# A change to a kernel

A Trainium2 kernel in raw Bass. Each change is traced through the code before it is run; then its result is given, and at the end why.

## The inputs

From the reference program:

~~~python
D_MODEL = 1024
BATCH = 1
SEQ = 256
DEPTH = 1
GRID_W = 64
CTX_LEN = 256
FNET_DIM = 512
FNET_GROUPS = 4
FNET_GROUP_DIM = FNET_DIM // FNET_GROUPS
HG_DIM = 512
HG_HEADS = 4
HG_HEAD_DIM = HG_DIM // HG_HEADS
HG_CHUNK = 16
D_FF = 2816
CONV_K = 3
N_MOD = 6
EPS = 1e-6
OFF_FNET = 0
OFF_Q = OFF_FNET + FNET_DIM
OFF_FF = OFF_Q + HG_DIM
OFF_FB = OFF_FF + HG_DIM
OFF_I = OFF_FB + HG_DIM
OFF_G = OFF_I + HG_DIM
OFF_GA = OFF_G + HG_DIM
OFF_GB = OFF_GA + D_MODEL
IN_DIM = OFF_GB + D_MODEL
N_MEM = 256
MIX_WIDTH = D_MODEL
POOL_WIDTH = MIX_WIDTH // 2
POOL_GROUPS = 4
POOL_GROUP_DIM = POOL_WIDTH // POOL_GROUPS
POOL_WINDOWS = (2, 4, 8, 16)
GLA_VALUE_WIDTH = MIX_WIDTH - POOL_WIDTH
GLA_KEY_WIDTH = GLA_VALUE_WIDTH // 2
GLA_HEADS = 4
GLA_DK = GLA_KEY_WIDTH // GLA_HEADS
GLA_DV = GLA_VALUE_WIDTH // GLA_HEADS
GLA_GATE_RANK = 16
GLA_GATE_NORMALIZER = 16.0
GLA_CHUNK = 64
OFF_Q_2 = POOL_WIDTH
OFF_K = OFF_Q_2 + GLA_KEY_WIDTH
OFF_V = OFF_K + GLA_KEY_WIDTH
def setup_inputs(seed=0):
    out = dict(first_inputs(seed))
    for name, value in second_inputs(seed + 1).items():
        if name != "x":
            out[name + "_2"] = value
    return out
def setup_inputs(seed=0):
    import zlib
    import numpy as np
    out = dict(_drawn_inputs(seed))
    spreads = {}
    factors = {'ctx': 3.802,
     'c_ctx': 3.253,
     'hg_lb': 8.0,
     'hg_onorm_g': 3.762,
     'ffn_conv_b': 7.614,
     'gk_b_2': 3.334,
     'gla_norm_w_2': 2.92,
     'norm_xattn_w_2': 8.0,
     'norm_mem_w_2': 6.968,
     'ffn_conv_b_2': 45.449,
     'norm_ffn_w_2': 8.0}
    for name, (base, spread) in spreads.items():
        noise = np.random.default_rng([zlib.crc32(name.encode()), seed]).standard_normal(out[name].shape)
        drawn = base * np.exp(spread * noise) if base else spread * noise
        out[name] = jnp.asarray(drawn.astype(out[name].dtype))
    for name, factor in factors.items():
        out[name] = (out[name] * factor).astype(out[name].dtype)
    return out
~~~

## The kernel

This version passes the check below. Parts that the changes do not touch are left out, as marked.

~~~python
import numpy as np
import concourse.bass as bass
from concourse import mybir
from contextlib import ExitStack
F32 = mybir.dt.float32
F32R = mybir.dt.float32r
U8 = mybir.dt.uint8
ALU = mybir.AluOpType
ACT = mybir.ActivationFunctionType
AX = mybir.AxisListType.X
KT = 8
L = 256
NFF = 22
RAW = 4
# ... lines 15 to 21 stand in the diff
VOFF = {}
_at = 0
for _n, _w in VEC:
    VOFF[_n] = _at
# ... lines 26 to 33 left out
class Queues:
    def __init__(self):
        self.ops = {e: [] for e in ("sync", "pe", "act", "dve", "pool")}
        self.count = {}
        self.marks = []
    def op(self, engine, fn, *after, signal=True):
        waits = {}
        def add(t):
            if t is None:
                return
            if isinstance(t, list):
                for x in t:
                    add(x)
            else:
                waits[t[0]] = max(waits.get(t[0], 0), t[1])
# ... lines 49 to 54 left out
        self.ops[engine].append((waits, fn, (engine, 1) if signal else None))
        return token
    def mark(self, name):
        self.marks.append((name, len(self.ops["pe"])))
    def dma(self, engine, sem, out, src, *after):
        self.count[sem] = self.count.get(sem, 0) + 16
        self.op(engine, lambda e: e.dma_start(out, src), *after, signal=False)
        waits, fn, _ = self.ops[engine][-1]
        self.ops[engine][-1] = (waits, fn, (sem, 16))
        return (sem, self.count[sem])
    def run(self, engine, eng, sems):
        seen = {}
        for waits, fn, inc in self.ops[engine]:
            for s, v in sorted(waits.items()):
                if seen.get(s, 0) < v:
                    eng.wait_ge(sems[s], v)
# ... lines 71 to 76 left out
        self.bufs, self.n, self.last = bufs, 0, [[] for _ in bufs]
    def take(self):
        i = self.n % len(self.bufs)
        self.n += 1
        last = self.last[i]
        assert last is not None, "a buffer is taken before it is given back"
        self.last[i] = None
        return i, self.bufs[i], last
    def give(self, i, *tokens):
        self.last[i] = list(tokens)
# ... lines 87 to 93 left out
    def load_more(self, upto=None):
        while self.plan is not None and self.loaded < (len(self.plan) if upto is None else upto):
            j = self.loaded
            if j >= RAW and j - RAW not in self.raw_free:
                return
            name, n, k0, k1, _ = self.plan[j]
            self.tok_load[j] = self.q.dma(
                "sync", f"w{j % RAW}", self.raw[:, j % RAW, 0:(k1 - k0) * 128],
                self.dram[name][n, :, k0 * 128:k1 * 128], self.raw_free.get(j - RAW))
            self.loaded += 1
# ... lines 104 to 127 left out
    def use(self, name, n, k0=0, k1=None, where="pool"):
        k1 = WEIGHTS[name][0] if k1 is None else k1
        i = len(self.used)
        self.used.append((name, n, k0, k1, where))
        if self.plan is None:
            z = self.hi[:, 0, :].rearrange("p (k n) -> p k n", k=8)
            return i, z, z, [], []
        assert self.plan[i] == self.used[i]
        self.load_more()
        self.split_more()
        s = self.hl_index[i] % HL
        hi = self.hi[:, s, :].rearrange("p (k n) -> p k n", k=8)
        lo = self.lo[:, s, :].rearrange("p (k n) -> p k n", k=8)
        return i, hi, lo, [self.tok_split[i][0]], [self.tok_split[i][1]]
# ... lines 142 to 145 left out
def emit(q, W, D, M, banks):
    op = q.op
    lin_ring = Ring(banks[0:4])
    aux_ring = Ring(banks[4:8])
    sq_ring = Ring([M["sq"][:, i, :] for i in range(2)])
    ht_ring = Ring([M["ht"][:, i, :] for i in range(2)])
    rs_ring = Ring([M["rstd"][:, :]])
    vec, ident, ones, cst = M["vec"], M["ident"], M["ones"], M["cst"]
    xT = M["xT"]
    def col(name, i=0, n=1):
        return vec[:, VOFF[name] + i:VOFF[name] + i + n]
    def pe(fn, *after, signal=False):
        return op("pe", fn, *after, signal=signal)
    def mm(out, lhsT, rhs, start, stop, *after, signal=False, share=False):
        return op("pe", lambda e: e.matmul(out, lhsT, rhs, start=start, stop=stop, skip_group_check=share),
                  *after, signal=signal)
    def act(out, in_, func, *after, **kw):
        return op("act", lambda e: e.activation(out, in_, func, **kw), *after)
    def tt(out, a, b, alu, *after, eng="dve"):
        return op(eng, lambda e: e.tensor_tensor(out, a, b, alu), *after)
    def ts(out, a, s1, s2, o1, o2, *after, eng="dve"):
        if o2 is None:
            return op(eng, lambda e: e.tensor_scalar(out, a, s1, None, o1), *after)
        return op(eng, lambda e: e.tensor_scalar(out, a, s1, s2, o1, o2), *after)
    def stt(out, a, s, b, o1, o2, *after):
        return op("dve", lambda e: e.scalar_tensor_tensor(out=out, in0=a, scalar=s, in1=b, op0=o1, op1=o2),
                  *after)
    def copy(out, a, *after, eng="dve"):
        return op(eng, lambda e: e.tensor_copy(out, a), *after)
    def memset(ap, v, *after, eng="dve"):
        return op(eng, lambda e: e.memset(ap, v), *after)
    def halves(hi, lo, src, *after, eng="dve", src2=None):
        a = act(hi, src, ACT.Copy, *after)
        b = tt(lo, src if src2 is None else src2, hi.bitcast(F32), ALU.subtract, a, *after, eng=eng)
        return [a, b]
    def lin(name, n, ps, xh, xl, x_tok, bank_free, k0=0, k1=None, first=True, last=True, where="pool"):
        k1 = WEIGHTS[name][0] if k1 is None else k1
        i, wh, wl, t_hi, t_lo = W.use(name, n, k0, k1, where)
        for k in range(k0, k1):
            a, z = first and k == k0, last and k == k1 - 1
            mm(ps, wh[:, k - k0, :], xh(k), a, False, t_hi, x_tok(k)[:1], bank_free if a else None)
            mm(ps, wl[:, k - k0, :], xh(k), False, False, t_lo)
# ... lines 188 to 196 stand in the diff
                ps = banks_[m // 2][:, (m % 2) * 256:(m % 2) * 256 + 256]
                for k4 in range(4):
                    k = 4 * half + k4
                    first, last = k == 0, k == KT - 1
                    mm(ps, xh(k, m), wh[:, k4, :], first and m % 2 == 0, False, t_hi, x_tok(k),
                       frees[m // 2] if first else None, share=True)
                    mm(ps, xh(k, m), wl[:, k4, :], False, False, t_lo, share=True)
                    t = mm(ps, xl(k, m), wh[:, k4, :], False, last, signal=m == count - 1 and k4 == 3, share=True)
            W.done(i, t)
        return t
    class Stats:
        def __init__(self, count, n):
            self.b, self.ps, self.free = aux_ring.take()
            self.count, self.n, self.i = count, n, 0
        def add(self, src, *after):
            s, sq, free = sq_ring.take()
            t = act(sq[:, 0:self.n], src, ACT.Square, free, *after)
            self.i += 1
            last = self.i == self.count
            m = mm(self.ps[:, 0:self.n], ones[:, :], sq[:, 0:self.n], self.i == 1, last, t, t_ones,
                   self.free if self.i == 1 else None, signal=True)
            sq_ring.give(s, m)
            self.t = m
            return t
        def add2(self, src, src2, after, after2):
            s, sq, free = sq_ring.take()
            act(sq[:, 0:L], src, ACT.Square, free, after)
            t = act(sq[:, L:2 * L], src2, ACT.Square, after2)
            self.i += 1
# ... lines 226 to 233 stand in the diff
            r, rs, free = rs_ring.take()
            t = act(rs[:, 0:self.n], self.ps[:, 0:self.n], ACT.Sqrt, self.t, t_cst, free,
                    scale=scale, bias=cst[:, eps_col:eps_col + 1])
            aux_ring.give(self.b, t)
            t = op("dve", lambda e: e.reciprocal(rs[:, 0:self.n], rs[:, 0:self.n]), t)
            return r, rs[:, 0:self.n], t
    def rcol_at(rs, t_rs, out):
        b, ps, free = aux_ring.take()
        for m in range(2):
            t = pe(lambda e, m=m: e.transpose(ps[:, m * 128:m * 128 + 128], rs[:, m * 128:m * 128 + 128], ident[:, :]),
                   t_rs, t_id, free, signal=True)
        t_misc["rcol"] = copy(out, ps[:, 0:256:128], t)
        aux_ring.give(b, t_misc["rcol"])
    t_misc = {}
    t_cb = []
    mod, amul = M["mod"], M["amul"]
    cb, cbx, junk, ada_buf = M["cb"], M["cbx"], M["junk"], M["ada_buf"]
    slot_free = {}
    def ada_load(engine, j, slot):
        t_misc["load", j] = (slot, q.dma(engine, f"a{slot}", ada_buf[:, slot, :], D["adaT"][j, :, :],
                                         slot_free.get(slot)))
    def ada_sum(j, who, out, c_rows, *after):
        slot, t = t_misc["load", j]
        t = op("dve", lambda e: e.tensor_tensor_reduce(out, ada_buf[:, slot, :], c_rows, 1.0, 0.0, ALU.mult,
# ... lines 258 to 285 stand in the diff
        if j >= end:
            return
        ada_at[0] += 1
        slot = t_misc["load", j][0]
        t = ada_sum(j, 0, ada_buf[:, slot, :], cb[:, :])
        if j + 2 < end:
            ada_load("sync", j + 2, slot)
        t_misc["ada"] = t
        if j % 8 == 7:
            t_misc["mod", j // 8] = tt(mod[:, j - 7:j + 1, 0], mod[:, j - 7:j + 1, 0], col("ada_b", j - 7, 8),
# ... lines 296 to 314 stand in the diff
    t_cst = memset(cst[:, 1:2], 1.0)
    def lb(h):
# ... lines 317 to 386 stand in the diff
    a0, a1 = col("hg_lb", 0, 4), col("hg_lb", 4, 4)
    t = tt(lbs[:, 0:4], a0, a1, ALU.max, t_vec)
    t0 = tt(lbs[:, 4:8], a0, lbs[:, 0:4], ALU.subtract, t)
    t1 = tt(lbs[:, 8:12], a1, lbs[:, 0:4], ALU.subtract, t)
    t = act(lbs[:, 4:12], lbs[:, 4:12], ACT.Exp, t0, t1)
    t2 = tt(lbs[:, 0:4], lbs[:, 4:8], lbs[:, 8:12], ALU.add, t, t1)
    t2 = op("dve", lambda e: e.reciprocal(lbs[:, 0:4], lbs[:, 0:4]), t2)
    t2 = tt(lbs[:, 12:16], lbs[:, 4:8], lbs[:, 0:4], ALU.mult, t2)
# ... lines 395 to 401 stand in the diff
        return hcl[:, k, 0:L]
    def ht_(k):
        return hc_tok[k]
    q.mark("w_in")
    f, kk, V = M["f"], M["kk"], M["V"]
    t_f = {}
    for j in range(8):
        d, h = j // 4, j % 4
        b, ps, free = lin_ring.take()
        t = lin("w_in", IN_FF + j, ps[:, :], lambda k: hch[:, k, :], lambda k: hcl[:, k, :], ht_, free)
        s, sg, fs = sq_ring.take()
# ... lines 413 to 419 stand in the diff
        ada_step()
    t_k = t_f[1, 3]
    for n in range(2):
        (ba, pa, fa), (bb, pb, fb) = lin_ring.take(), lin_ring.take()
        t = lin_tok("w_in_t", 2 + n, [pa, pb], lambda k, m: hch[:, k, m * 128:m * 128 + 128],
                    lambda k, m: hcl[:, k, m * 128:m * 128 + 128], ht_, [fa, fb])
        for i, (b, ps) in enumerate(((ba, pa), (bb, pb))):
            t_V = act(V[:, 2 * i:2 * i + 2, n * 256:n * 256 + 256], ps[:, :].rearrange("p (m n) -> p m n", m=2),
                      ACT.Copy, t)
            lin_ring.give(b, t_V)
# ... lines 430 to 436 stand in the diff
        op("dve", lambda e, h=h: e.tensor_tensor_scan(
            suf[:, 0, h, 254::-1], f[:, 1, 0, h, 255:0:-1], one255, 1.0, ALU.mult, ALU.mult), t_f[0, h], t_one)
        t_suf = op("dve", lambda e, h=h: e.tensor_tensor_scan(
            suf[:, 1, h, 1:256], f[:, 1, 1, h, 0:255], one255, 1.0, ALU.mult, ALU.mult), t_f[1, h], t_one)
    t_kc = [tt(kk[:, 1, d, :, :], kk[:, 1, d, :, :], suf[:, d, :, :], ALU.mult, t_suf, t_k) for d in range(2)]
    q.mark("q")
    qx, Q2 = M["qx"], M["Q2"]
    for h in range(4):
        b, ps, free = lin_ring.take()
# ... lines 446 to 455 left out
    q.mark("ctxS")
    t_kcT = []
    for d in range(2):
        for s_ in range(2):
            b, ps, free = aux_ring.take()
            for h in range(4):
# ... lines 462 to 468 stand in the diff
    for d in range(2):
        b, ps, free = aux_ring.take()
        for h in range(4):
            for s_ in range(2):
                t = mm(ps[:, h * 128:h * 128 + 128], kcT[:, d, s_, h, :], V[:, 2 + s_, h * 128:h * 128 + 128],
                       s_ == 0, s_ == 1, t_kcT, t_V, free, signal=True)
# ... lines 475 to 477 left out
    gab, Gs, FN, t_gab = M["gab"], M["Gs"], M["FN"], {}
    def fill_gate(j):
        b, ps, free = lin_ring.take()
        t = lin("w_in", IN_GA + j, ps[:, 0:L], hx, hxl, ht_, free)
        t_gab[j] = act(gab[:, j, :], ps[:, 0:L], ACT.Sigmoid, t, t_S0_pe, t_misc["diag"])
        lin_ring.give(b, t_gab[j])
# ... lines 484 to 497 stand in the diff
            + [lambda j=j: fill_gate(j) for j in range(16)])
    def fillers(n):
        for _ in range(n):
            if fill:
                fill.pop(0)()
    A, Tt, mask = M["A"], M["T"], M["mask"]
# ... lines 504 to 518 left out
        b, ps, free = aux_ring.take()
# ... lines 520 to 534 left out
    t_upd, t_tot = [t_Q, t_ks], t_k
    for level in range(7):
        s = 1 << level
        for st_ in range(2):
            b, ps, free = aux_ring.take()
            for h in range(4):
# ... lines 541 to 544 left out
                t_sc = mm(block_cols(out, s, 0), kx[:, 1, h, tile], block_cols(Q2[:, 0, h, tile], s, 0),
                          True, True, signal=h == 3)
# ... lines 547 to 555 left out
        for buf, odd, tx, to in ((Q2[:, 1], 1, T[0], 0), (Q2[:, 0], 0, T[1], 1),
                                 (kx[:, 0], 0, T[0], 1), (kx[:, 1], 1, T[1], 0)):
# ... lines 558 to 562 left out
        t_upd, t_tot = u, tn
    T = tots(7)
    t_A2 = []
    for st_ in range(2):
        b, ps, free = aux_ring.take()
# ... lines 568 to 571 left out
        t_A2.append(copy(A[:, st_, :, (1 - st_) * 128:(1 - st_) * 128 + 128],
                         ps[:, :].rearrange("p (h n) -> p h n", h=4), t, t_kc))
        aux_ring.give(b, t_A2[-1])
    t_Qf = [tt(Q2[:, 1, :, 128:256], Q2[:, 1, :, 128:256], T[0][:, :, 0:1].broadcast_to((128, 4, 128)),
               ALU.mult, t, t_tot, t_upd),
            tt(Q2[:, 0, :, 0:128], Q2[:, 0, :, 0:128], T[1][:, :, 1:2].broadcast_to((128, 4, 128)),
# ... lines 578 to 589 stand in the diff
                t = stt(ht[:, 0:L], ps[:, j * L:j * L + L], gain(h), rs[:, j * L:j * L + L],
                        ALU.mult, ALU.mult, t_rs, free)
                t2 = tt(ht[:, 0:L], ht[:, 0:L], gate(h), ALU.mult, t, gate_tok(h))
# ... lines 593 to 599 stand in the diff
        b, ps, free = aux_ring.take()
        for j in range(2):
            h = 2 * n + j
            o = ps[:, j * L:j * L + L]
            hs = slice(h * 128, h * 128 + 128)
            mm(o, V[:, 0, hs], A[:, 0, h, :], True, False, t_A2, t_pick, free)
            mm(o, V[:, 1, hs], A[:, 1, h, :], False, False)
            mm(o, S0[:, 0, h, :], Q2[:, 1, h, :], False, False, t_Qf, t_S0)
# ... lines 608 to 613 stand in the diff
    dft, PP, fmh, fml = M["dft"], M["PP"], M["fmh"], M["fml"]
    fm_tok = []
    for g in range(4):
        b, ps, free = lin_ring.take()
        for m in range(2):
            t = mm(ps[:, :], FN[:, m, g * 128:g * 128 + 128], dft[:, m * 512:m * 512 + 512], m == 0, m == 1,
                   t_misc["fn", g], t_dft, free, signal=m == 1)
        t = act(PP[:, g, :], ps[:, :], ACT.Copy, t, t_hc_free)
        lin_ring.give(b, t)
        b, ps, free = lin_ring.take()
        mm(ps[:, 0:L], dft[:, 1024:1152], PP[:, g, 0:L], True, False, t, free)
        t = mm(ps[:, 0:L], dft[:, 1152:1280], PP[:, g, L:2 * L], False, True, signal=True)
# ... lines 626 to 631 stand in the diff
    over = [t_o, t_Qf, t_pick, t_A2]
    t_cb[:] = [act(cb[:, :], cb[:, :], ACT.Silu,
                   q.dma("sync", "l_cb2", cb[:, :], D["c_row"].broadcast_to((128, 1024)), over))]
    for slot in (4, 5):
        slot_free[slot] = over
        ada_load("sync", 36 + slot, slot)
    for j in range(8):
        ada_step(48)
        b, ps, free = lin_ring.take()
# ... lines 641 to 648 stand in the diff
        h, ht, free = ht_ring.take()
        t = tt(ht[:, 0:L], ps[:, 0:L], gab[:, 8 + j, :], ALU.mult, t, free, t_gab[8 + j])
        lin_ring.give(b, t)
# ... lines 652 to 658 stand in the diff
            b, ps, free = lin_ring.take()
            for n, (k0, k1) in enumerate(chunks):
                t = lin(name, j, ps[:, 0:L], xh, xl, x_tok, free, k0, k1, n == 0, n == len(chunks) - 1)
            if gate is None:
                t = tt(xT[:, j, :], ps[:, 0:L], xT[:, j, :], ALU.add, t, x_tok_old)
            else:
# ... lines 665 to 681 stand in the diff
        ri, rs, t_rs = st.rsqrt(1.0 / 1024, 0)
        out = []
        for k in range(KT):
            h, ht, free = ht_ring.take()
            t = stt(ht[:, 0:L], xT[:, k, :], gain(k), rs, ALU.mult, ALU.mult, t_rs, toks[k], free, extra)
            if shift is not None:
                t = ts(ht[:, 0:L], ht[:, 0:L], shift(k), None, ALU.add, None, t)
            out.append(halves(dst_hi[:, k, :], dst_lo[:, k, :], ht[:, 0:L], t, dst_free))
            ht_ring.give(h, *out[-1])
        rs_ring.give(ri, t)
        return out, t
    t_pe_now = ("pe", q.count["pe"])
# ... lines 694 to 699 stand in the diff
        g_tok = []
        chain, shut = {}, []
# ... lines 702 to 715 left out
        for i in range(NFF):
            ins = []
            for half in range(2):
# ... lines 719 to 724 left out
                t = act(acc, ps[:, 0:L], ACT.Identity, t, a_free, free0, scale=conv.weight(n, conv.centre),
                        bias=conv.bias(n))
# ... lines 727 to 733 left out
            for tap in conv.others:
                for half, (n, p, z, t, a, acc) in enumerate(ins):
                    dst, src = conv.shifted(acc, z, tap)
# ... lines 737 to 773 left out
    st, x_toks = ffn("up", "down", h2h, h2l, h2_tok, conv, pads, accs, sgs, M["gh"], M["gl"],
                     [t_pe_now, x_toks], lambda j: mod[:, 40 + j, 0:1], t_misc["mod", 5], t_xread)
    q.mark("x2norm")
    ri, rs, t_rs = st.rsqrt(1.0 / 1024, 0)
    st = Stats(KT, L)
    toks = []
# ... lines 780 to 795 left out
    B = M
# ... lines 797 to 806 left out
    gl_, zb, az, lg, cs2 = B["glow"], B["zb"], B["az"], B["lg"], B["cs2"]
    b, ps, free = lin_ring.take()
# ... lines 809 to 811 left out
    b, ps, free = lin_ring.take()
# ... lines 813 to 834 left out
        b, ps, free = lin_ring.take()
# ... lines 836 to 839 left out
        b, ps, free = lin_ring.take()
# ... lines 841 to 850 left out
    pp, V2, rg = B["pp"], B["V2"], B["rg"]
    for g in range(4):
        b, ps, free = lin_ring.take()
# ... lines 854 to 867 left out
        b, ps, free = lin_ring.take()
# ... lines 869 to 878 left out
    def pairs(key, ksl, query, qsl, *after):
        out = []
        for p in range(2):
            b, ps, free = aux_ring.take()
            for i in range(2):
                r = slice(64 * p, 64 * p + 64)
                t = mm(ps[:, i * 128:i * 128 + 128], key[r, i, ksl], query[r, i, qsl], True, True, after, free,
                       signal=i == 1)
# ... lines 887 to 900 left out
    for p, (b, ps, t) in enumerate(pairs(k128, slice(0, 128), q128, slice(0, 128), t_128)):
# ... lines 902 to 904 left out
        b, ps, free = lin_ring.take()
# ... lines 906 to 910 left out
    o_banks = []
    for n in range(2):
        b, ps, free = aux_ring.take()
        for j in range(2):
            h = 2 * n + j
            o = ps[:, j * L:j * L + L]
            hs = slice(h * 128, h * 128 + 128)
# ... lines 918 to 923 stand in the diff
        b, ps, free = lin_ring.take()
        t = mm(ps[:, 0:L], B["poolw"][:, g * 128:g * 128 + 128], pl[:, g, :], True, True, t_pl, t_pw, free,
               signal=True)
        h, ht, free = ht_ring.take()
        t = ts(ht[:, 0:L], ps[:, 0:L], col("pool_scale_2", g), None, ALU.mult, None, t, free)
# ... lines 929 to 936 stand in the diff
    q.mark("xattn")
    t_pe_now = ("pe", q.count["pe"])
    hm_tok, t_xread = norm_halves(st, lambda k: col("norm_xattn_w_2", k), x_toks, hmh, hml, t_pe_now)
    qT, E, PT, oh, ol, sm = B["qT"], B["E"], B["PT"], B["oh"], B["ol"], B["sm"]
# ... lines 941 to 945 left out
    def scores(h):
        b, ps, free = aux_ring.take()
        for s_ in range(2):
# ... lines 949 to 955 left out
        ei, ee, free = e_ring.take()
        for s_ in range(2):
            t_ex = act(ee[:, s_ * L:s_ * L + L], ps[:, s_ * L:s_ * L + L], ACT.Exp, t, free, free4,
                       scale=1.0 / 16, bias=nm[:, s_:s_ + 1], accum_out=su[:, s_:s_ + 1])
        aux_ring.give(b, t_ex)
        t = op("dve", lambda e: e.reciprocal(rc, su), t_ex)
        for s_ in range(2):
            t_pr = ts(ee[:, s_ * L:s_ * L + L], ee[:, s_ * L:s_ * L + L], rc[:, s_:s_ + 1], None, ALU.mult, None, t)
        soft[h] = (ei, ee, t_pr)
    def mix(h):
        ei, ee, t = soft.pop(h)
        b, ps, free = aux_ring.take()
        for m in range(2):
            for s_ in range(2):
                tp = pe(lambda e, o=ps[:, m * L + s_ * 128:m * L + s_ * 128 + 128],
                        i=ee[:, s_ * L + m * 128:s_ * L + m * 128 + 128]: e.transpose(o, i, ident[:, :]),
                        t, free, signal=True)
        e_ring.give(ei, tp)
        pi, pt, free = pt_ring.take()
        t = act(pt, ps[:, :], ACT.Copy, tp, free, free4)
        aux_ring.give(b, t)
        b, ps, free = lin_ring.take()
# ... lines 978 to 984 stand in the diff
        o_tok.extend([pair, pair])
        lin_ring.give(b, *pair)
    t_qT = []
    for h in range(4):
        for i in range(2):
            b, ps, free = lin_ring.take()
# ... lines 991 to 1000 stand in the diff
    q.mark("ffn2n")
    t_pe_now = ("pe", q.count["pe"])
    hf_tok, t_xread = norm_halves(st, lambda k: col("norm_ffn_w_2", k), x_toks, hmh, hml, t_pe_now)
    conv = Conv1()
    st, x_toks = ffn("up2", "down2", hmh, hml, hf_tok, conv, pads, accs, sgs, M["gh"], M["gl"],
                     [t_pe_now, x_toks], None, None, t_xread)
    q.mark("final")
    ri, rs, t_rs = st.rsqrt(1.0 / 1024, 0)
# ... lines 1009 to 1013 left out
def program(nc, D):
    with ExitStack() as ctx:
        def at(name, kb, shape, dt=F32):
            return nc.alloc_sbuf_tensor_at(name, shape, dt, offset=MEM0 + int(kb * 1024))
        M = {}
        def put(name, kb, shape, dt=F32):
            M[name] = at(name, kb, shape, dt)
        put("vec", 0, [128, NVEC])
        put("ident", 3.5, [128, 128])
        put("ones", 4, [128, 128])
# ... lines 1024 to 1030 stand in the diff
        put("sm", 11.75, [128, 32])
        put("xT", 12, [128, 8, L])
        put("kT", 20, [128, 8, L])
        put("vM", 28, [128, 2, 1024])
        put("raw", 36, [128, RAW, 1024])
        put("whi", 52, [128, HL, 1024], F32R)
        put("wlo", 68, [128, HL, 1024], F32R)
        put("sq", 84, [128, 2, 512])
        put("ht", 88, [128, 2, 512])
# ... lines 1040 to 1052 stand in the diff
        put("kk", Z + 48, [128, 2, 2, 4, L])
        put("T", Z + 56, [128, 2048])
        put("mh", Z + 48, [128, 8, L], F32R)
        put("ml", Z + 56, [128, 8, L], F32R)
        put("Q2", Z + 64, [128, 2, 4, L])
# ... lines 1058 to 1065 stand in the diff
        put("cb", Z + 72, [128, 1024])
        put("Gs", Z + 100, [128, 4, L])
        put("FN", Z + 104, [128, 2, 512])
# ... lines 1069 to 1109 left out
        banks = [ctx.enter_context(nc.psum_tensor(f"bank{i}", [128, 512], F32)) for i in range(8)]
# ... lines 1111 to 1115 left out
        _, first = compose(None)
        q, _ = compose(first.used)
        names = sorted({s for ops in q.ops.values() for _, _, inc in ops if inc for s in [inc[0]]})
        sems = {s: ctx.enter_context(nc.semaphore(f"s_{s}")) for s in names}
        block = ctx.enter_context(nc.Block())
        @block.sync
        def _(eng):
            q.run("sync", eng, sems)
        @block.tensor
        def _(eng):
            q.run("pe", eng, sems)
        @block.scalar
        def _(eng):
            q.run("act", eng, sems)
        @block.vector
        def _(eng):
            q.run("dve", eng, sems)
        @block.gpsimd
        def _(eng):
            q.run("pool", eng, sems)
def constants():
# ... lines 1137 to 1141 left out
    scale = 1.0 / np.sqrt(L * 128.0)
# ... lines 1143 to 1151 left out
    mask = np.concatenate(masks, axis=1).astype(np.float32)
# ... lines 1153 to 1155 left out
def kernel(**inputs):
# ... lines 1157 to 1176 left out
    w_in2 = np.concatenate([w2[:, 0:1536], w2[:, 1552:2064], w2[:, 1536:1552],
                            np.zeros((1024, 112), np.float32)], axis=1)
    arrays = {
        "vec": np.ascontiguousarray(np.concatenate([columns(n, w) for n, w in VEC], axis=1)),
        "xT": tokens(x["x"]), "ctxT": tokens(x["ctx"]), "memT": tokens(x["mem_2"]),
# ... lines 1182 to 1187 stand in the diff
        "w_in2_t": blocks_t(w2[:, 1024:1536]), "w_in": blocks(x["w_in"][0]),
        "w_a": blocks(x["w_a"][0]), "w_b": blocks(x["w_b"][0]), "w_out": blocks(x["w_out"][0]),
        "up": blocks(x["ffn_up"][0]), "down": blocks(x["ffn_down"][0]), "w_in2": blocks(w_in2),
# ... lines 1191 to 1195 left out
    D = {n: nc.dram_tensor(f"in_{n}", a.shape, mybir.dt.from_np(a.dtype), kind="ExternalInput").ap()
         for n, a in arrays.items()}
    D["out"] = nc.dram_tensor("out_y", (128, 8, L), F32, kind="ExternalOutput").ap()
# ... lines 1199 to 1202 left out
~~~

## The check

Each version is built for the chip and then run in the instruction-level simulator with its race detector on. The run must end, and the outputs must be finite and agree with the reference within bounds. A version can fail by a data race, a semaphore race, a deadlock, NaN or inf, wrong values, a read of memory that it has not written, or a refusal by the build. The simulator fills memory that was never written with NaN and refuses most reads of bytes that still belong to an earlier tile.

## Change 1, to the kernel above

~~~diff
--- before.py
+++ after.py
@@ -15,7 +15,7 @@
 HL = 4
 MEM0 = 16512
 EPS = 1e-6
-VEC = [("ada_b", 48), ("norm1_g", 8), ("norm2_g", 8), ("final_g", 8),
+VEC = [("c", 8), ("c_ctx", 8), ("ada_b", 48), ("norm1_g", 8), ("norm2_g", 8), ("final_g", 8),
        ("norm_mix_w_2", 8), ("norm_xattn_w_2", 8), ("norm_mem_w_2", 8), ("norm_ffn_w_2", 8),
        ("norm_final_w_2", 8), ("hg_onorm_g", 4), ("gla_norm_w_2", 1), ("hg_lb", 8), ("pool_scale_2", 4),
        ("gk_b_2", 2), ("ffn_conv_b", 44), ("ffn_conv_b_2", 44), ("ffn_conv_w", 396), ("ffn_conv_w_2", 132)]
@@ -188,9 +188,9 @@
             t = mm(ps, wh[:, k - k0, :], xl(k), False, z, x_tok(k), signal=k == k1 - 1)
         W.done(i, t)
         return t
-    def lin_tok(name, n, banks_, xh, xl, x_tok, frees):
+    def lin_tok(name, n, banks_, xh, xl, x_tok, frees, where="pool"):
         for half in range(2):
-            i, wh, wl, t_hi, t_lo = W.use(name, 2 * n + half)
+            i, wh, wl, t_hi, t_lo = W.use(name, 2 * n + half, where=where if half else "pool")
             wh, wl = (w.rearrange("p k n -> p (k n)").rearrange("p (k n) -> p k n", n=256) for w in (wh, wl))
             count = 2 * len(banks_)
             for m in range(count):
@@ -226,8 +226,8 @@
             self.t = mm(self.ps[:, :], ones[:, :], sq[:, :], self.i == 1, self.i == self.count, t, t_ones,
                         self.free if self.i == 1 else None, signal=True)
             sq_ring.give(s, self.t)
-        def rsqrt_to(self, out, scale, eps_col):
-            t = act(out, self.ps[:, 0:self.n], ACT.Sqrt, self.t, t_cst, scale=scale, bias=cst[:, eps_col:eps_col + 1])
+        def rsqrt_to(self, out, scale, eps_col, *free):
+            t = act(out, self.ps[:, 0:self.n], ACT.Sqrt, self.t, t_cst, free, scale=scale, bias=cst[:, eps_col:eps_col + 1])
             aux_ring.give(self.b, t)
             return op("dve", lambda e: e.reciprocal(out, out), t)
         def rsqrt(self, scale, eps_col):
@@ -258,28 +258,11 @@
                                                        ALU.add, mod[:, j, who:who + 1]), t, t_cb, after)
         slot_free[slot] = t
         return t
-    FIRST = [k + 8 * part for k in range(KT) for part in range(2)]
-    first_at = [0, 0]
-    def first_load(engine):
-        i = first_at[0]
-        if i < 16:
-            ada_load(engine, FIRST[i], i % 6)
-            first_at[0] += 1
-    def first_step():
-        i = first_at[1]
-        if i == 16:
-            return
-        first_at[1] += 1
-        j = FIRST[i]
+    def shift_step(j):
         t_misc["junk"] = ada_sum(j, 1, junk[:, :], cbx[:, :], t_misc.get("junk"))
-        t = ada_sum(j, 0, ada_buf[:, i % 6, :], cb[:, :], t_misc["junk"])
-        first_load("sync")
-        if i % 2:
-            k = i // 2
-            t = tt(mod[:, k:k + 9:8, :], mod[:, k:k + 9:8, :],
-                   vec[:, VOFF["ada_b"] + k:VOFF["ada_b"] + k + 9:8].unsqueeze(2).broadcast_to((128, 2, 2)),
-                   ALU.add, t)
-            t_misc["amul", k] = ts(amul[:, k, :], mod[:, k + 8, :], 1.0, col("norm1_g", k), ALU.add, ALU.mult, t)
+        t_misc["shift"] = ada_sum(j, 0, ada_buf[:, j % 6, :], cb[:, :], t_misc["junk"])
+        if j < 2:
+            ada_load("sync", j + 6, j)
     ada_at = [16]
     def ada_step(end=40):
         j = ada_at[0]
@@ -296,19 +279,21 @@
                                        ALU.add, t)
     t_cb0 = q.dma("act", "l_cb", M["cb"][:, :], D["c_row"].broadcast_to((128, 1024)))
     t_cbx0 = q.dma("act", "l_cbx", M["cbx"][:, :], D["cc_row"].broadcast_to((128, 1024)))
-    t_mem = [q.dma("act", f"l_mem{i}", M["memT"][:, 4 * i:4 * i + 4, :], D["memT"][:, 4 * i:4 * i + 4, :])
-             for i in range(2)]
     t_vec = q.dma("sync", "l_vec", vec[:, :], D["vec"])
-    first_load("sync")
-    first_load("sync")
-    W.load_more(2)
-    first_load("sync")
-    first_load("sync")
-    W.load_more()
-    first_load("sync")
-    first_load("sync")
-    t_x = q.dma("sync", "l_x", xT[:, :, :], D["xT"])
-    t_ctx = q.dma("sync", "l_ctx", M["ctxT"][:, :, :], D["ctxT"])
+    ada_sc, cs, arow = M["ada_sc"], M["cs"], M["arow"]
+    t_x, t_ctx, t_sc = [], [], []
+    def scale_load():
+        k = len(t_sc)
+        t_sc.append(q.dma("sync", f"l_sc{k}", ada_sc[:, k, :], D["ada"][k, :, :]))
+    for j in range(6):
+        ada_load("sync", j, j)
+        if j:
+            scale_load()
+        if 1 < j < 4:
+            i = j - 2
+            s = slice(4 * i, 4 * i + 4)
+            t_x.append(q.dma("sync", f"l_x{i}", xT[:, s, :], D["xT"][:, s, :]))
+            t_ctx.append(q.dma("sync", f"l_ctx{i}", M["ctxT"][:, s, :], D["ctxT"][:, s, :]))
     t_id = q.dma("sync", "l_id", ident[:, :], D["ident"])
     t_ones = memset(ones[:, :], 1.0)
     memset(cst[:, 0:1], EPS)
@@ -317,70 +302,77 @@
         return lbs[:, 12 + h:13 + h]
     def omlb(h):
         return lbs[:, 16 + h:17 + h]
+    act(cs[:, :, 0], col("c", 0, 8), ACT.Silu, t_vec)
+    t_cs = act(cs[:, :, 1], col("c_ctx", 0, 8), ACT.Silu, t_vec)
     t_cb.extend([act(v[:, :], v[:, :], ACT.Silu, t) for v, t in ((cb, t_cb0), (cbx, t_cbx0))])
-    q.mark("mem")
-    memT, mnh, mnl = M["memT"], M["mnh"], M["mnl"]
-    st = Stats(KT, L)
-    mn_tok = []
+    q.mark("mod")
+    hch, hcl, ctxT = M["hch"], M["hcl"], M["ctxT"]
+    rows = [lin_ring.take() for _ in range(2)]
+    st_x = Stats(KT, 2 * L)
     for k in range(KT):
-        st.add(memT[:, k, :], t_mem[k // 4])
-        h, ht, free = ht_ring.take()
-        t = act(ht[:, 0:L], memT[:, k, :], ACT.Copy, t_mem[k // 4], t_vec, free, scale=col("norm_mem_w_2", k))
-        mn_tok.append(halves(mnh[:, k, :], mnl[:, k, :], ht[:, 0:L], t, eng="pool"))
-        ht_ring.give(h, *mn_tok[-1])
-    t_mem_read = t
-    rs_mem = M["rs_mem"]
-    first_step()
-    first_step()
-    t_rs_mem = st.rsqrt_to(rs_mem[:, :], 1.0 / 1024, 0)
-    for _ in range(4):
-        first_step()
-    kT, vM = M["kT"], M["vM"]
-    hch, hcl, ctxT = M["hch"], M["hcl"], M["ctxT"]
-    t_kv = []
+        if k == 6:
+            W.load_more()
+        shift_step(k)
+        if k in (2, 3, 4):
+            scale_load()
+        for h in range(2):
+            b, ps, free = rows[h]
+            t_ada = mm(ps[0:2, :], cs[:, k, :], ada_sc[:, k, h * 512:h * 512 + 512], k == 0, k == KT - 1,
+                       t_sc[k], t_cs, free, signal=True)
+        st_x.add2(xT[:, k, :], ctxT[:, k, :], t_x[k // 4], t_ctx[k // 4])
+    for n, (b, ps, free) in enumerate(rows):
+        t_row = act(arow[:, n * 512:n * 512 + 512], ps[0:2, :], ACT.Copy, t_ada)
+        lin_ring.give(b, t_row)
+    ri, rs, t_rs = st_x.rsqrt(1.0 / 1024, 0)
+    b, ps, free = aux_ring.take()
+    for j in range(8):
+        t = pe(lambda e, j=j, ps=ps: e.transpose(ps[:, 2 * j:2 * j + 2], arow[:, j * 128:j * 128 + 128], ident[0:2, 0:2]),
+               t_row, t_id, free, signal=True)
+    t = tt(mod[:, 8:16, :], ps[:, 0:16].rearrange("p (j w) -> p j w", w=2),
+           col("ada_b", 8, 8).unsqueeze(2).broadcast_to((128, 8, 2)), ALU.add, t, t_vec)
+    aux_ring.give(b, t)
+    t_amul = stt(amul[:, :, :], mod[:, 8:16, :], 1.0, col("norm1_g", 0, 8).unsqueeze(2).broadcast_to((128, 8, 2)),
+                 ALU.add, ALU.mult, t)
+    t_shift = tt(mod[:, 0:8, :], mod[:, 0:8, :], col("ada_b", 0, 8).unsqueeze(2).broadcast_to((128, 8, 2)),
+                 ALU.add, t_misc["shift"], t_vec)
     hc_tok = []
-    def hc_step(k):
+    for k in range(KT):
         h, ht, free = ht_ring.take()
         toks = []
         for w, src in enumerate((xT, ctxT)):
             c = slice(w * L, w * L + L)
-            t = stt(ht[:, c], src[:, k, :], amul[:, k, w:w + 1], rs[:, c], ALU.mult, ALU.mult, t_rs,
-                    t_misc["amul", k], free)
-            t = act(ht[:, c], ht[:, c], ACT.Identity, t, bias=mod[:, k, w:w + 1])
-            toks.append(t)
+            t = stt(ht[:, c], src[:, k, :], amul[:, k, w:w + 1], rs[:, c], ALU.mult, ALU.mult, t_rs, t_amul, free)
+            toks.append(act(ht[:, c], ht[:, c], ACT.Identity, t, t_shift, bias=mod[:, k, w:w + 1]))
         hc_tok.append(halves(hch[:, k, :], hcl[:, k, :], ht, toks, eng="pool"))
         ht_ring.give(h, *hc_tok[-1])
-    st_x = Stats(KT, 2 * L)
-    rcol = M["rcol"]
-    for j in range(8):
+    rs_ring.give(ri, t)
+    ada_load("sync", 16, 4)
+    ada_load("sync", 17, 5)
+    memT, mnh, mnl, kT, vM = M["memT"], M["mnh"], M["mnl"], M["kT"], M["vM"]
+    rs_mem, rcol = M["rs_mem"], M["rcol"]
+    mn_tok, t_k0, t_kv = [], [], []
+    def mem_step(k, t_mem, free):
+        if k == 0:
+            t_misc["st"] = Stats(KT, L)
+        t_misc["st"].add(memT[:, k, :], t_mem)
+        h, ht, f_ = ht_ring.take()
+        t = act(ht[:, 0:L], memT[:, k, :], ACT.Copy, t_mem, f_, scale=col("norm_mem_w_2", k))
+        mn_tok.append(halves(mnh[:, k, :], mnl[:, k, :], ht[:, 0:L], t, free))
+        ht_ring.give(h, *mn_tok[-1])
+    def mem_key(j):
         b, ps, free = lin_ring.take()
         t = lin("wk", j, ps[:, 0:L], lambda k: mnh[:, k, :], lambda k: mnl[:, k, :], lambda k: mn_tok[k], free)
-        t_kv.append(act(kT[:, j, :], ps[:, 0:L], ACT.Copy, t))
+        t_k0.append(act(kT[:, j, :], ps[:, 0:L], ACT.Copy, t))
+        lin_ring.give(b, t_k0[-1])
+    def mem_value(n):
+        b, ps, free = lin_ring.take()
+        t = lin_tok("wv", n, [ps], lambda k, m: mnh[:, k, m * 128:m * 128 + 128],
+                    lambda k, m: mnl[:, k, m * 128:m * 128 + 128], lambda k: mn_tok[k], [free])
+        for m in range(2):
+            t_kv.append(act(vM[:, m, n * 256:n * 256 + 256], ps[:, m * 256:m * 256 + 256], ACT.Copy, t, t_misc["rcol"],
+                            scale=rcol[:, m:m + 1]))
         lin_ring.give(b, t_kv[-1])
-        if 1 <= j < 3:
-            for k in range(4 * j - 4, 4 * j):
-                st_x.add2(xT[:, k, :], ctxT[:, k, :], t_x, t_ctx)
-        if j == 0:
-            rcol_at(rs_mem, t_rs_mem, rcol[:, 0:2])
-            t_rcol = t_misc["rcol"]
-        if j == 3:
-            ri, rs, t_rs = st_x.rsqrt(1.0 / 1024, 0)
-        first_step()
-        if j >= 4:
-            hc_step(j - 4)
-    for n in range(4):
-        b, ps, free = lin_ring.take()
-        t_mn_pe = lin_tok("wv", n, [ps], lambda k, m: mnh[:, k, m * 128:m * 128 + 128],
-                          lambda k, m: mnl[:, k, m * 128:m * 128 + 128], lambda k: mn_tok[k], [free])
-        for m in range(2):
-            t = act(vM[:, m, n * 256:n * 256 + 256], ps[:, m * 256:m * 256 + 256], ACT.Copy, t_mn_pe, t_rcol,
-                    scale=rcol[:, m:m + 1])
-        t_kv.append(t)
-        lin_ring.give(b, t)
-        first_step()
-        hc_step(4 + n)
-    rs_ring.give(ri, hc_tok[-1][1])
-    t_msk = q.dma("sync", "l_msk", M["maskf"][:, :], D["mask"], hc_tok[-1], t_misc["junk"])
+    t_msk = q.dma("sync", "l_msk", M["maskf"][:, :], D["mask"], t_ada)
     t_msk = copy(M["mask"][:, :], M["maskf"][:, :], t_msk, eng="pool")
     t_dft = q.dma("sync", "l_dft", M["dft"][:, :], D["dft"])
     lbs = M["lbs"]
@@ -395,7 +387,7 @@
     t_lb = ts(lbs[:, 16:20], lbs[:, 12:16], -1.0, 1.0, ALU.mult, ALU.add, t2)
     ada_load("sync", 16, 4)
     ada_load("sync", 17, 5)
-    t_ctx_read = hc_tok[-1]
+    t_ctx_read = [hc_tok[-1], t_misc["shift"]]
     def hx(k):
         return hch[:, k, 0:L]
     def hxl(k):
@@ -413,7 +405,7 @@
         t = act(sg, ps[:, :], ACT.Sigmoid, t, fs)
         lin_ring.give(b, t)
         t = ts(f[:, :, d, h, :], sg.rearrange("p (w t) -> p w t", w=2), omlb(h), lb(h), ALU.mult, ALU.add,
-               t, t_lb, t_mem_read, t_ctx_read, mn_tok[-1])
+               t, t_lb, t_ctx_read)
         sq_ring.give(s, t)
         t_f[d, h] = ts(kk[:, :, d, h, :], f[:, :, d, h, :], -1.0, 1.0, ALU.mult, ALU.add, t)
         ada_step()
@@ -430,7 +422,7 @@
         for _ in range(4):
             ada_step()
     suf, kcT, S0 = M["suf"], M["kcT"], M["S0"]
-    memset(suf[:, 0, :, 255:256], 1.0, t_mn_pe)
+    memset(suf[:, 0, :, 255:256], 1.0, t_ada)
     t_one = memset(suf[:, 1, :, 0:1], 1.0)
     one255 = cst[:, 1:2].broadcast_to((128, 255))
     for h in range(4):
@@ -462,7 +454,7 @@
                 src = kk[:, 1, d, h, s_ * 128:s_ * 128 + 128]
                 t = pe(lambda e, o=ps[:, h * 128:h * 128 + 128], i=src: e.transpose(o, i, ident[:, :]),
                        t_kc, t_id, free, signal=h == 3)
-            t = act(kcT[:, d, s_, :, :], ps[:, :].rearrange("p (h n) -> p h n", h=4), ACT.Copy, t, t_mn_pe)
+            t = act(kcT[:, d, s_, :, :], ps[:, :].rearrange("p (h n) -> p h n", h=4), ACT.Copy, t)
             t_kcT.append(t)
             aux_ring.give(b, t)
     t_S0 = []
@@ -484,14 +476,15 @@
     def fill_g(h):
         b, ps, free = lin_ring.take()
         t = lin("w_in", IN_G + h, ps[:, 0:L], hx, hxl, ht_, free)
-        t = act(Gs[:, h, :], ps[:, 0:L], ACT.Sigmoid, t)
+        t = act(Gs[:, h, :], ps[:, 0:L], ACT.Sigmoid, t, t_msk)
         t_misc["g", h] = tt(Gs[:, h, :], ps[:, 0:L], Gs[:, h, :], ALU.mult, t)
         lin_ring.give(b, t_misc["g", h])
     def fill_fnet(n):
         b, ps, free = lin_ring.take()
         t = lin_tok("w_in_t", n, [ps], lambda k, m: hch[:, k, m * 128:m * 128 + 128],
                     lambda k, m: hcl[:, k, m * 128:m * 128 + 128], ht_, [free])
-        t = act(FN[:, :, n * 256:n * 256 + 256], ps[:, :].rearrange("p (m n) -> p m n", m=2), ACT.Copy, t)
+        t = act(FN[:, :, n * 256:n * 256 + 256], ps[:, :].rearrange("p (m n) -> p m n", m=2), ACT.Copy, t,
+                t_msk)
         t_misc["fn", 2 * n] = t_misc["fn", 2 * n + 1] = t
         lin_ring.give(b, t)
     fill = ([lambda h=h: fill_fnet(h) for h in range(2)] + [lambda h=h: fill_g(h) for h in range(4)]
@@ -578,12 +571,16 @@
                ALU.mult, t, t_tot, t_upd)]
     fillers(1)
     q.mark("readout")
-    def heads_norm(o_banks, gain, gate, gate_tok, dst_hi, dst_lo, dst_free):
-        toks = []
-        for n, (b, ps, t_o) in enumerate(o_banks):
+    def heads_stats(o_banks, bufs, *free):
+        out = []
+        for (b, ps, t_o), rs in zip(o_banks, bufs):
             st = Stats(1, 512)
             st.add(ps[:, :], t_o)
-            ri, rs, t_rs = st.rsqrt(1.0 / 128, 0)
+            out.append((st, rs))
+        return [(rs, st.rsqrt_to(rs, 1.0 / 128, 0, *free)) for st, rs in out]
+    def heads_norm(o_banks, stats, gain, gate, gate_tok, dst_hi, dst_lo, dst_free):
+        toks = []
+        for n, ((b, ps, t_o), (rs, t_rs)) in enumerate(zip(o_banks, stats)):
             for j in range(2):
                 h = 2 * n + j
                 hi_, ht, free = ht_ring.take()
@@ -593,7 +590,6 @@
                 toks.append(halves(dst_hi[:, h, :], dst_lo[:, h, :], ht[:, 0:L], t2, dst_free))
                 ht_ring.give(hi_, *toks[-1])
             aux_ring.give(b, t)
-            rs_ring.give(ri, t)
         return toks
     o_banks = []
     for n in range(2):
@@ -608,6 +604,7 @@
             t = mm(o, S0[:, 1, h, :], Q2[:, 0, h, :], False, True, signal=True)
         o_banks.append((b, ps, t))
     t_o = t
+    stats = heads_stats(o_banks, (M["hr"][:, 0, :], M["hr"][:, 1, :]), t_upd, t_Qf, t_o)
     fillers(99)
     t_hc_free = ("pe", q.count["pe"])
     q.mark("fourier")
@@ -626,6 +623,8 @@
         fm_tok.append(halves(fmh[:, g, :], fml[:, g, :], ps[:, 0:L], t, t_hc_free))
         lin_ring.give(b, *fm_tok[-1])
     ybh, ybl = M["ybh"], M["ybl"]
+    yb_tok = heads_norm(o_banks, stats, lambda h: col("hg_onorm_g", h), lambda h: Gs[:, h, :],
+                        lambda h: t_misc["g", h], ybh, ybl, t_hc_free)
     q.mark("merge")
     mh, ml = M["mh"], M["ml"]
     m_tok = []
@@ -641,8 +640,6 @@
         t = lin("w_a", j, ps[:, 0:L], lambda k: fmh[:, k, :], lambda k: fml[:, k, :], lambda k: fm_tok[k], free)
         t_gab[j] = tt(gab[:, j, :], ps[:, 0:L], gab[:, j, :], ALU.mult, t, t_gab[j])
         lin_ring.give(b, t_gab[j])
-    yb_tok = heads_norm(o_banks, lambda h: col("hg_onorm_g", h), lambda h: Gs[:, h, :],
-                        lambda h: t_misc["g", h], ybh, ybl, t_hc_free)
     for j in range(8):
         b, ps, free = lin_ring.take()
         t = lin("w_b", j, ps[:, 0:L], lambda k: ybh[:, k, :], lambda k: ybl[:, k, :], lambda k: yb_tok[k], free)
@@ -652,7 +649,7 @@
         t = tt(ht[:, 0:L], ht[:, 0:L], gab[:, j, :], ALU.add, t, t_gab[j])
         m_tok.append(halves(mh[:, j, :], ml[:, j, :], ht[:, 0:L], t, t_o, t_upd, t_Qf))
         ht_ring.give(h, *m_tok[-1])
-    def residual(name, xh, xl, x_tok, chunks, gate, gate_tok, x_tok_old):
+    def residual(name, xh, xl, x_tok, chunks, gate, gate_tok, x_tok_old, beside=None):
         st = Stats(KT, L)
         toks, kept = [], None
         for j in range(8):
@@ -665,17 +662,22 @@
                 t = stt(xT[:, j, :], ps[:, 0:L], gate(j), xT[:, j, :], ALU.mult, ALU.add, t, gate_tok, x_tok_old)
             lin_ring.give(b, t)
             toks.append(t)
+            if beside is not None:
+                beside(j)
             if kept is not None:
                 st.add(xT[:, kept, :], toks[kept])
             kept = j
         st.add(xT[:, 7, :], toks[7])
         return st, toks
     q.mark("w_out")
-    t_kv.append(tt(kT[:, :, :], kT[:, :, :], rs_mem[:, :].unsqueeze(1).broadcast_to((128, 8, L)), ALU.mult, t_kv))
+    t_mem = q.dma("sync", "l_mem", memT[:, :, :], D["memT"], t_o, t_upd, t_Qf, t_hc_free)
+    over = [("act", q.count["act"]), ("dve", q.count["dve"]), ("pool", q.count["pool"]), t_hc_free]
     ONE = [(0, 8)]
     DOWN = [(0, 8), (8, 16), (16, 22)]
     st, x_toks = residual("w_out", lambda k: mh[:, k, :], lambda k: ml[:, k, :], lambda k: m_tok[k], ONE,
-                          lambda j: mod[:, 16 + j, 0:1], t_misc["mod", 2], hc_tok[-1])
+                          lambda j: mod[:, 16 + j, 0:1], t_misc["mod", 2], hc_tok[-1],
+                          lambda j: mem_step(j, t_mem, over))
+    t_rs_mem = t_misc["st"].rsqrt_to(rs_mem[:, :], 1.0 / 1024, 0)
     t_amul = stt(amul[:, :, 0], mod[:, 32:40, 0], 1.0, col("norm2_g", 0, 8), ALU.add, ALU.mult,
                  t_misc["mod", 4])
     def norm_halves(st, gain, toks, dst_hi, dst_lo, dst_free, shift=None, extra=None):
@@ -694,6 +696,9 @@
     h2h, h2l = M["h2h"], M["h2l"]
     h2_tok, t_xread = norm_halves(st, lambda k: amul[:, k, 0:1], x_toks, h2h, h2l, t_pe_now,
                                   shift=lambda k: mod[:, 24 + k, 0:1], extra=[t_amul, t_misc["mod", 3]])
+    for j in range(4):
+        mem_key(j)
+    rcol_at(rs_mem, t_rs_mem, rcol[:, 0:2])
     def ffn(up, down, hh, hl, h_tok, conv, pads, accs, sgs, gh, gl, free0, gate, gate_tok, x_old):
         q.mark(up)
         pad_ring, acc_ring, sg_ring = Ring(pads), Ring(accs), Ring(sgs)
@@ -918,6 +923,7 @@
             mm(o, V2[:, 0, hs], A2[:, 0, a2(h), :], True, False, t_A2, t_pick, t_V2, free)
             t = mm(o, V2[:, 1, hs], A2[:, 1, a2(h), :], False, True, signal=True)
         o_banks.append((b, ps, t))
+    stats = heads_stats(o_banks, (B["zb"][:, :], B["az"][:, :]))
     cth, ctl = B["cth"], B["ctl"]
     ct_tok = []
     for g in range(4):
@@ -929,8 +935,12 @@
         lin_ring.give(b, t)
         ct_tok.append(halves(cth[:, g, :], ctl[:, g, :], ht[:, 0:L], t, free3))
         ht_ring.give(h, *ct_tok[-1])
-    ct_tok += heads_norm(o_banks, lambda h: col("gla_norm_w_2"), lambda h: rg[:, h, :],
+    ct_tok += heads_norm(o_banks, stats, lambda h: col("gla_norm_w_2"), lambda h: rg[:, h, :],
                          lambda h: t_misc["r", h], cth[:, 4:8, :], ctl[:, 4:8, :], free3)
+    for j in range(4, 8):
+        mem_key(j)
+    t_kv.append(tt(kT[:, :, :], kT[:, :, :], rs_mem[:, :].unsqueeze(1).broadcast_to((128, 8, L)), ALU.mult, t_k0,
+                   t_rs_mem))
     q.mark("w_out2")
     st, x_toks = residual("w_out2", lambda k: cth[:, k, :], lambda k: ctl[:, k, :], lambda k: ct_tok[k], ONE,
                           None, None, t_xread)
@@ -978,7 +988,7 @@
         for i in range(2):
             for m in range(2):
                 t2 = mm(ps[:, i * L:i * L + L], vM[:, m, (2 * h + i) * 128:(2 * h + i) * 128 + 128],
-                        pt[:, m * L:m * L + L], m == 0, m == 1, t, free, signal=i == 1 and m == 1)
+                        pt[:, m * L:m * L + L], m == 0, m == 1, t, t_kv, free, signal=i == 1 and m == 1)
         pt_ring.give(pi, t2)
         pair = halves(oh[:, 2 * h:2 * h + 2, :].rearrange("p a b -> p (a b)"),
                       ol[:, 2 * h:2 * h + 2, :].rearrange("p a b -> p (a b)"), ps[:, :], t2, free4)
@@ -991,10 +1001,10 @@
             t = lin("wq", 2 * h + i, ps[:, 0:L], mh_, ml_, lambda k: hm_tok[k], free)
             t_qT.append(act(qT[:, 2 * h + i, :], ps[:, 0:L], ACT.Copy, t, free4))
             lin_ring.give(b, t_qT[-1])
-        if h >= 2:
-            mix(h - 2)
         scores(h)
-    mix(2)
+        if h:
+            mix(h - 1)
+        mem_value(h)
     mix(3)
     st, x_toks = residual("wo", lambda k: oh[:, k, :], lambda k: ol[:, k, :], lambda k: o_tok[k], ONE,
                           None, None, t_xread)
@@ -1024,7 +1034,8 @@
         put("mask", 4.5, [128, 1280], U8)
         put("cst", 5.75, [128, 2])
         put("dft", 6, [128, 1280])
-        put("rcol", 11, [128, 4])
+        put("cs", 11, [128, 8, 2])
+        put("rcol", 11.0625, [128, 4])
         put("mod", 11.125, [128, 48, 2])
         put("amul", 11.5, [128, 8, 2])
         put("lbs", 11.625, [128, 20])
@@ -1040,13 +1051,16 @@
         put("rstd", 92, [128, 512])
         Z = 94
         put("maskf", Z + 100, [128, 1280])
-        put("rs_mem", Z + 112, [128, L])
+        put("rs_mem", 10, [128, L])
         put("ada_buf", Z + 48, [128, 6, 1024])
-        put("junk", Z + 100, [128, 1024])
-        put("cbx", Z + 104, [128, 1024])
+        put("ada_sc", Z + 76, [128, 8, 1024])
+        put("junk", Z + 32, [128, 1024])
+        put("cbx", Z + 36, [128, 1024])
+        put("arow", Z + 108, [2, 1024])
+        put("hr", Z + 32, [128, 2, 512])
         put("hch", Z, [128, 8, 512], F32R)
         put("hcl", Z + 16, [128, 8, 512], F32R)
-        put("memT", Z + 32, [128, 8, L])
+        put("memT", Z + 36, [128, 8, L])
         put("ctxT", Z + 40, [128, 8, L])
         put("f", Z + 32, [128, 2, 2, 4, L])
         put("A", Z + 40, [128, 2, 4, L])
@@ -1058,8 +1072,8 @@
         put("qx", Z + 72, [128, 4, L])
         put("V", Z + 76, [128, 4, 512])
         put("gab", Z + 84, [128, 16, L])
-        put("mnh", Z + 84, [128, 8, L], F32R)
-        put("mnl", Z + 92, [128, 8, L], F32R)
+        put("mnh", Z + 97.5, [128, 8, L], F32R)
+        put("mnl", Z + 105.5, [128, 8, L], F32R)
         put("kcT", Z + 84, [128, 2, 2, 4, 128])
         put("suf", Z + 92, [128, 2, 4, L])
         put("ksum", Z + 92, [128, 4, L])
@@ -1182,6 +1196,7 @@
         "pool_w": np.ascontiguousarray(x["pool_w_2"][0].transpose(1, 0, 2).reshape(128, 512)),
         "gk_w2": np.ascontiguousarray(x["gk_w2_2"][0]),
         "wk": blocks(x["xattn_wkv_2"][0][:, 0:1024]), "wv": blocks_t(x["xattn_wkv_2"][0][:, 1024:2048]),
+        "ada": np.ascontiguousarray(x["ada_w"][0][:, 1024:2048].reshape(8, 128, 1024)),
         "c_row": np.ascontiguousarray(x["c"]), "cc_row": np.ascontiguousarray(x["c_ctx"].reshape(1, 1024)),
         "adaT": np.ascontiguousarray(x["ada_w"][0].T.reshape(48, 128, 1024)),
         "w_in_t": blocks_t(np.concatenate([x["w_in"][0][:, 0:512], x["w_in"][0][:, 2048:2560]], axis=1)),
~~~

### Trace

1. The hunks in order.
- `VEC`: gains `c` and `c_ctx`, 16 columns.
- `lin_tok`: gains `where`, default unchanged.
- `rsqrt_to`: gains `*free`.
- Ada: `first_load`/`first_step` give way to `shift_step` on slots `j % 6`, semaphores a0..a5.
- Loads: x and ctx in halves, `ada_sc` under l_sc0..7.
- The mem phase gives way to "mod": two `lin_ring` rows, `arow`, transposes, then hc. `mem_step`, `mem_key` and `mem_value` become helpers. Loads of ada 16/17 are added.
- `t_ctx_read`, the `f`, `suf`, `kcT` waits, `Gs` and `FN` waits: altered.
- `heads_stats` is split from `heads_norm`, using `hr`, later `zb`/`az`.
- `residual` gains `beside`; `memT` is loaded at w_out; keys and values are made later.
- Layout: `cs`, `rcol`, `rs_mem`, `ada_sc`, `junk`, `cbx`, `arow`, `hr`, `memT`, `mnh`, `mnl`.
- Host: the array `ada`.

2. Does `vec` still fit? The widths sum to 747; with 16 more, 763 floats, 3052 bytes. `ident` starts at 3.5 KiB, 3584 bytes. It fits. The top of memory: `mnl` ends at Z+113.5 = 207.5 KiB, 16512 + 212480 = 228992 bytes, below 224 KiB = 229376. `cs` is 64 bytes at 11, so `rcol` at 11.0625 follows it and ends before `mod` at 11.125.

3. Are all `ada_sc` blocks loaded before use? The opening loop calls `scale_load()` for j = 1..5, giving k = 0..4; the mod loop calls it at k = 2, 3, 4, giving 5, 6, 7. `t_sc[5]` therefore exists by k = 5, and each block has its own semaphore.

4. Are the row matmuls right? `cs[:, k, :]` is [128, 2], the moving block [128, 512], the output `ps[0:2, :]`, one bank each, `k == 0` starting and `k == 7` ending. The two groups lie in different banks and Stats in a third. The transposes read `arow[:, j*128:...]` as [2, 128] with `ident[0:2, 0:2]` and write columns 2j, 2j+1, which `p (j w)` reads back; w = 0 is `c`, w = 1 is `c_ctx`, matching `who`. Host columns 1024:2048 are the scale part that `mod[:, 8:16]` held. The body of `columns` is left out.

5. Can the new start deadlock? Sync issues ada 0..5, sc0..4, x, ctx, then ada 6 waits on `slot_free[0]` from DVE. DVE needs `t_cb`, two early ACT ops fed by the act queue's DMAs. PE at k = 5 needs sc5, issued behind ada 6 and 7. Mask waits `t_ada`, whose loads are all earlier on sync. No cycle.

6. The ada slots by hand. j = 0..5 fill slots 0..5, so a0..a5 reach 16. `shift_step(0)` and `(1)` reload slots 0 and 1 with 6 and 7, a0 and a1 reaching 32. `shift_step(4)` sets `slot_free[4]`, `shift_step(5)` sets `slot_free[5]`. After hc come the added lines `ada_load("sync", 16, 4)` and `ada_load("sync", 17, 5)`: a4 and a5 count to 32.

7. Is that the only load of 16? The hunk around `t_lb` shows, as unchanged context just before `t_ctx_read`, `ada_load("sync", 16, 4)` and `ada_load("sync", 17, 5)` once more. Both pairs are in the file. The second load of 16 writes the same 4 KiB per partition of slot 4 and raises a4 to 48. Its wait is `slot_free.get(4)`, still the token of `shift_step(4)`, because `ada_step` has not run between. `run` skips a value already seen, so the second DMA has no new wait at all.

8. Does anything else on sync order the two? Between them stand l_msk, waiting on `t_ada` (a PE count), and l_dft, with no wait. The lbs lines are ACT and DVE work. Nothing waits on a4 at 32. The Trainium skill's DMA page says two DMAs through the same engine and queue are pipelined and not ordered in their writes, and that only the completion semaphore orders them. So two writes of `ada_buf[:, 4, :]` are in flight together, and likewise slot 5.

9. Does the later wait hide it? `t_misc["load", 16]` holds a4 = 48, so `ada_step` reads only after both have landed. The data is identical, so values would be right and no wait can be met by the wrong increment. What remains is the unordered write-write pair.

10. The reused bytes. `f` (Z+32..48) covers `junk`, `cbx` and `ctxT`: its wait on `hc_tok[-1]` and the last shift covers their readers. `V` (Z+76..84) over `ada_sc` is written after a later PE token; `suf` waits `t_ada`, and `kcT` a later transpose. `maskf` (Z+100..105) waits `t_ada`; `Gs` and `FN` wait `t_msk`, the pool copy out of it.

11. Late mem. The `memT` DMA waits `t_o, t_upd, t_Qf, t_hc_free`, covering `A` and the printed users of `f`. `mnh`/`mnl` wait `over`; the `FN` matmuls are covered because the `PP` copies on ACT follow them. `rs_mem` at 10 lies on the tail of `dft` (6..11); its Sqrt waits a mem-stat matmul, behind the Fourier reads in PE order. Whether ffn or second-layer buffers touch Z+97.5..113.5 is left out.

12. The aux ring: two output banks plus two Stats banks make four; `rsqrt_to` returns two and `heads_norm` two before `residual` takes again. There, the x and mem Stats hold two. `mix(h-1)` follows `mem_value(h-1)`, and its `t_kv` holds those tokens. The shape of `zb`/`az` is left out.

13. Weighing: the arithmetic and the other printed lifetimes hold. The duplicated loads of slots 4 and 5 are issued on every schedule with no order between their writes, while carrying equal bytes. The forecast is a data race at `ada_buf` slot 4; the remaining doubt is whether the detector treats DMAs on one queue as ordered.

Verdict before the run: it fails with a data race (chance of passing: 33 in 100).

### Result

The version failed with a data race.

~~~text
RaceCondition: Single-core race (core 0)
WRITE(ada_buf_72) without proper synchronization with prior op WRITE(ada_buf_72) that updates s_a4 to 32, but this WRITE only waited on s_a4 >= 16. Both are SDMA packets (numbered per (queue, engine) ring, over the whole run, in the order their producers registered them): prior is packets on HWDGE queue of SP (qSPDynamicHW) engines 0,1,2,3,4,5,6,7,8,9,10,11,12,13,14,15 (#26 on engine 0); current is packets on HWDGE queue of SP (qSPDynamicHW) engines 0,1,2,3,4,5,6,7,8,9,10,11,12,13,14,15 (#30 on engine 0): same ring (engine 0), but no packet from #26 up to (not including) #30 carries DMB or WB, [cut]
Prior Instruction I-178 :  SP DMACopy wait:S[s_dve]>=13 out=[dt.float32@ada_buf_72_set+4096:[[6144, 128], [1, 1024]]] in=[dt.float32@in_adaT_set+2097152:[[1024, 128], [1, 1024]]] queue=qSPDynamicHW mode=Copy oob_is_err=True cce_op=AluOpType.bypass single_packet=False ant_dge_precooked=True  update:S[s_a4]+=16
Current Instruction I-184 :  SP DMACopy out=[dt.float32@ada_buf_72_set+4096:[[6144, 128], [1, 1024]]] in=[dt.float32@in_adaT_set+2097152:[[1024, 128], [1, 1024]]] queue=qSPDynamicHW mode=Copy oob_is_err=True cce_op=AluOpType.bypass single_packet=False ant_dge_precooked=True  update:S[s_a4]+=16
~~~

## Trying a fix

Steps 7 and 8 found it: I-178 (#26, waiting on s_dve >= 13, raising s_a4 to 32) is the added load of 16; I-184 (#30), waitless, is the older one before `t_ctx_read`. One load must remain; dropping the older pair, 17's included, keeps the change's early one.

~~~diff
--- before.py
+++ after.py
@@ -386,6 +386,4 @@
     t2 = tt(lbs[:, 12:16], lbs[:, 4:8], lbs[:, 0:4], ALU.mult, t2)
     t_lb = ts(lbs[:, 16:20], lbs[:, 12:16], -1.0, 1.0, ALU.mult, ALU.add, t2)
-    ada_load("sync", 16, 4)
-    ada_load("sync", 17, 5)
     t_ctx_read = [hc_tok[-1], t_misc["shift"]]
     def hx(k):
~~~

Each of slots 4 and 5 then has one load after its shift sums, ordered by `slot_free`. `t_misc["load", 16]` and `t_misc["load", 17]` carry counts of 32 on a4 and a5, which `ada_step` waits for before it reads and reloads. No buffer moves. The remaining risk is a later fault that this race hid, most likely where `mnh` and `mnl` must survive the first feed-forward and second-layer buffers, whose places are left out. Chance of passing: 80 in 100.

The patched version passed the check.

The run confirms that removing the older pair clears the race and that no other printed lifetime trips the check; the patched version was not run on a chip. It cures the fault: blocks 16 and 17 are fetched once each, with no wait added and no part of the change given up. Deleting the newer pair is another place to mend, untried. "Each of slots 4 and 5 then has one load" holds only until `ada_step` loads block `j + 2`.

## Why change 1 failed

The rule, from the Trainium skill's DMA page: one ring does not order two writes; the order that a kernel author has is a wait for the first DMA's full completion count. Before the change the pair after `t_lb` was the only load of blocks 16 and 17, behind each slot's last sums through `slot_free`. By the code a chip would not be harmed: both writes carry equal bytes, and `ada_sum` waits for both (not run on a chip).

The trace in hindsight. The forecast was right and by the real cause. Step 7 found the duplicated `ada_load` lines; step 8 decided it, since neither l_msk nor l_dft orders the two writes.

The result settles the doubt in step 13: the detector does not treat write after write on one ring as ordered. Steps 4, 11 and 12 rested partly on left-out lines (`columns`, later buffers, the shape of `zb`/`az`). The patched version leaves those lines as they are, and it passed in the simulator. Step 9's claim that values would be right with both loads was not run.

To carry over. When a change moves a prefetch earlier, search the unchanged context for the old call: two loads of one slot with no consumer between them share a stale free token, and the queue does not order their writes.
